# Gate arithmetic of the HGRN2 forget path moved into ScalarE activations, and softmax normalisation in the NSA units batched with its clamp rearranged

A Trainium2 kernel in Tile, reviewed for correctness before it was run.

## The reference

~~~python
import jax, jax.numpy as jnp
from jax import lax
import numpy as np
D_MODEL = 1024
BATCH = 1
SEQ = 1024
DEPTH = 1
HG_HEADS = 8
HG_DK = 128
HG_DV = D_MODEL // HG_HEADS
HG_KW = HG_HEADS * HG_DK
HG_VW = HG_HEADS * HG_DV
HG_CHUNK = 64
NSA_HEADS = 16
NSA_KV_HEADS = 4
NSA_GROUP = NSA_HEADS // NSA_KV_HEADS
NSA_DIM = 64
NSA_QW = NSA_HEADS * NSA_DIM
NSA_KVW = NSA_KV_HEADS * NSA_DIM
CMP_LEN = 32
CMP_STRIDE = 16
CMP_HIDDEN = 256
SEL_BLOCK = 64
SEL_TOPN = 8
SEL_FORCE = 1000.0
WINDOW = 512
NSA_Q_BLOCK = 32
ROPE_THETA = 10000.0
D_FF = ((8 * D_MODEL + 3 * 256 - 1) // (3 * 256)) * 256
DN_ALPHA = (2.0 * DEPTH) ** 0.25
DN_BETA = (8.0 * DEPTH) ** -0.25
LN_EPS = 1e-5
RMS_EPS = 1e-6
IN_SIZES = (HG_KW, HG_KW, HG_VW, HG_VW,
            NSA_QW, NSA_KVW, NSA_KVW, NSA_KVW, NSA_KVW, NSA_KVW, NSA_KVW,
            3 * NSA_HEADS, D_MODEL, D_MODEL)
IN_SPLITS = tuple(int(v) for v in np.cumsum(IN_SIZES)[:-1])
N_IN = int(sum(IN_SIZES))
kernel_name = 'hybrid_hgrn2_nsa_deepnorm_block'
def layer_norm(x, g, b):
    x = x.astype(jnp.float32)
    mu = jnp.mean(x, -1, keepdims=True)
    var = jnp.mean(jnp.square(x - mu), -1, keepdims=True)
    return (x - mu) * lax.rsqrt(var + LN_EPS) * g.astype(jnp.float32) + b.astype(jnp.float32)
def rope(x, positions):
    half = x.shape[-1] // 2
    inv_freq = ROPE_THETA ** (-jnp.arange(half, dtype=jnp.float32) / half)
    ang = positions.astype(jnp.float32)[..., None] * inv_freq
    cos = jnp.cos(ang)[:, :, None, :]
    sin = jnp.sin(ang)[:, :, None, :]
    x = x.astype(jnp.float32)
    x1, x2 = x[..., :half], x[..., half:]
    return jnp.concatenate([x1 * cos - x2 * sin, x2 * cos + x1 * sin], -1)
def masked_softmax(s, mask):
    s = jnp.where(mask, s, -1e30)
    m = jnp.max(s, -1, keepdims=True)
    e = jnp.where(mask, jnp.exp(s - m), 0.0)
    return e / jnp.maximum(jnp.sum(e, -1, keepdims=True), 1e-30)
def overlap_matrix(n_cmp, n_blk):
    cs = np.arange(n_cmp)[:, None] * CMP_STRIDE
    bs = np.arange(n_blk)[None, :] * SEL_BLOCK
    ov = np.minimum(cs + CMP_LEN, bs + SEL_BLOCK) - np.maximum(cs, bs)
    return (np.clip(ov, 0, None) / CMP_LEN).astype(np.float32)
def hgrn2_mix(q, f_logit, i, g, lb, norm_g):
    f32 = jnp.float32
    B, S, _ = q.shape
    H, C = HG_HEADS, HG_CHUNK
    nc = S // C
    def heads(t, d):
        return t.astype(f32).reshape(B, nc, C, H, d).transpose(0, 3, 1, 2, 4)
    f = lb + (1.0 - lb) * jax.nn.sigmoid(f_logit.astype(f32))
    q_h = heads(q, HG_DK)
    k_h = heads(1.0 - f, HG_DK)
    v_h = heads(i, HG_DV)
    b = jnp.cumsum(heads(jnp.log(f), HG_DK), axis=3)
    b_last = b[:, :, :, -1:, :]
    q_dec = q_h * jnp.exp(b)
    k_inv = k_h * jnp.exp(-b)
    k_end = k_h * jnp.exp(b_last - b)
    causal = jnp.tril(jnp.ones((C, C), dtype=bool))
    attn = jnp.where(causal, jnp.einsum('bhntk,bhnsk->bhnts', q_dec, k_inv), 0.0)
    o_intra = jnp.einsum('bhnts,bhnsv->bhntv', attn, v_h)
    def step(state, xs):
        qd, ke, v, decay = xs
        o = jnp.einsum('bhtk,bhkv->bhtv', qd, state)
        state = decay[..., None] * state + jnp.einsum('bhsk,bhsv->bhkv', ke, v)
        return state, o
    xs = (jnp.moveaxis(q_dec, 2, 0), jnp.moveaxis(k_end, 2, 0), jnp.moveaxis(v_h, 2, 0),
          jnp.moveaxis(jnp.exp(b_last[:, :, :, 0, :]), 2, 0))
    state0 = jnp.zeros((B, H, HG_DK, HG_DV), f32)
    _, o_inter = lax.scan(step, state0, xs)
    o = o_intra + jnp.moveaxis(o_inter, 0, 2)
    o = o.transpose(0, 2, 3, 1, 4).reshape(B, S, H, HG_DV)
    o = o * lax.rsqrt(jnp.mean(jnp.square(o), -1, keepdims=True) + RMS_EPS) * norm_g.astype(f32)
    return o.reshape(B, S, HG_VW) * jax.nn.silu(g.astype(f32))
def compress(t, pos_emb, w1, b1, w2, b2):
    B, S, H, d = t.shape
    n_cmp = (S - CMP_LEN) // CMP_STRIDE + 1
    idx = np.arange(n_cmp)[:, None] * CMP_STRIDE + np.arange(CMP_LEN)[None, :]
    blk = t[:, idx] + pos_emb[None, None, :, None, :]
    blk = blk.transpose(0, 1, 3, 2, 4).reshape(B, n_cmp, H, CMP_LEN * d)
    hdn = jax.nn.silu(blk @ w1 + b1)
    return hdn @ w2 + b2
def nsa_mix(q, k_cmp, v_cmp, k_sel, v_sel, k_win, v_win, gates):
    f32 = jnp.float32
    B, S = q.shape[:2]
    KV, G, D, QB = NSA_KV_HEADS, NSA_GROUP, NSA_DIM, NSA_Q_BLOCK
    n_blk = S // SEL_BLOCK
    top_n = min(SEL_TOPN, n_blk)
    n_cmp = k_cmp.shape[1]
    cmp_end = jnp.asarray(np.arange(n_cmp) * CMP_STRIDE + CMP_LEN - 1)
    overlap = jnp.asarray(overlap_matrix(n_cmp, n_blk))
    scale = D ** -0.5
    ks_blk = k_sel.reshape(B, n_blk, SEL_BLOCK, KV, D).transpose(0, 3, 1, 2, 4)
    vs_blk = v_sel.reshape(B, n_blk, SEL_BLOCK, KV, D).transpose(0, 3, 1, 2, 4)
    kw_pad = jnp.pad(k_win, ((0, 0), (WINDOW, 0), (0, 0), (0, 0)))
    vw_pad = jnp.pad(v_win, ((0, 0), (WINDOW, 0), (0, 0), (0, 0)))
    gates = jax.nn.sigmoid(gates.astype(f32)).reshape(B, S, 3, KV, G)
    b_idx = jnp.arange(B)[:, None, None, None]
    h_idx = jnp.arange(KV)[None, :, None, None]
    blk_ids = jnp.arange(n_blk)
    sub_pos = jnp.arange(SEL_BLOCK)
    def one_block(i):
        q0 = i * QB
        t = q0 + jnp.arange(QB)
        qb = lax.dynamic_slice_in_dim(q, q0, QB, 1).reshape(B, QB, KV, G, D)
        s_c = jnp.einsum('bqhgd,bnhd->bhgqn', qb, k_cmp) * scale
        p_c = masked_softmax(s_c, cmp_end[None, :] <= t[:, None])
        o_c = jnp.einsum('bhgqn,bnhd->bqhgd', p_c, v_cmp)
        imp = jnp.einsum('bhgqn,nk->bhqk', p_c, overlap)
        cur = t // SEL_BLOCK
        blk_ok = blk_ids[None, :] <= cur[:, None]
        forced = ((blk_ids[None, :] == 0) | (blk_ids[None, :] == cur[:, None])
                  | (blk_ids[None, :] == cur[:, None] - 1))
        score = jnp.where(blk_ok, imp + SEL_FORCE * forced, -1.0)
        _, sel = lax.top_k(score, top_n)
        sel_ok = sel <= cur[None, None, :, None]
        k_g = ks_blk[b_idx, h_idx, sel].reshape(B, KV, QB, top_n * SEL_BLOCK, D)
        v_g = vs_blk[b_idx, h_idx, sel].reshape(B, KV, QB, top_n * SEL_BLOCK, D)
        key_pos = sel[..., None] * SEL_BLOCK + sub_pos
        mask_s = (sel_ok[..., None] & (key_pos <= t[None, None, :, None, None])
                  ).reshape(B, KV, QB, top_n * SEL_BLOCK)
        s_s = jnp.einsum('bqhgd,bhqmd->bhgqm', qb, k_g) * scale
        p_s = masked_softmax(s_s, mask_s[:, :, None])
        o_s = jnp.einsum('bhgqm,bhqmd->bqhgd', p_s, v_g)
        k_wb = lax.dynamic_slice_in_dim(kw_pad, q0, WINDOW + QB, 1)
        v_wb = lax.dynamic_slice_in_dim(vw_pad, q0, WINDOW + QB, 1)
        w_pos = q0 - WINDOW + jnp.arange(WINDOW + QB)
        mask_w = ((w_pos[None, :] >= 0) & (w_pos[None, :] <= t[:, None])
                  & (w_pos[None, :] > t[:, None] - WINDOW))
        s_w = jnp.einsum('bqhgd,bkhd->bhgqk', qb, k_wb) * scale
        p_w = masked_softmax(s_w, mask_w)
        o_w = jnp.einsum('bhgqk,bkhd->bqhgd', p_w, v_wb)
        g = lax.dynamic_slice_in_dim(gates, q0, QB, 1)
        o = (g[:, :, 0, :, :, None] * o_c + g[:, :, 1, :, :, None] * o_s
             + g[:, :, 2, :, :, None] * o_w)
        return o.reshape(B, QB, NSA_QW)
    out = lax.map(one_block, jnp.arange(S // QB))
    return out.transpose(1, 0, 2, 3).reshape(B, S, NSA_QW)
def setup_inputs(seed: int = 0) -> dict:
    key = jax.random.key(seed)
    ks = jax.random.split(key, 32)
    n = lambda k, shape: jax.random.normal(k, shape, jnp.float32)
    L = DEPTH
    cin = CMP_LEN * NSA_DIM
    return {
        'x': n(ks[0], (BATCH, SEQ, D_MODEL)),
        'positions': jnp.broadcast_to(jnp.arange(SEQ, dtype=jnp.int32), (BATCH, SEQ)),
        'w_in': n(ks[1], (L, D_MODEL, N_IN)) * D_MODEL ** -0.5,
        'hg_lb_logits': n(ks[2], (DEPTH + 1, HG_KW)) * 0.5,
        'hg_norm_g': 1.0 + 0.02 * n(ks[3], (L, HG_DV)),
        'cmp_k_pos': 0.02 * n(ks[4], (L, CMP_LEN, NSA_DIM)),
        'cmp_k_w1': n(ks[5], (L, cin, CMP_HIDDEN)) * cin ** -0.5,
        'cmp_k_b1': 0.01 * n(ks[6], (L, CMP_HIDDEN)),
        'cmp_k_w2': n(ks[7], (L, CMP_HIDDEN, NSA_DIM)) * CMP_HIDDEN ** -0.5,
        'cmp_k_b2': 0.01 * n(ks[8], (L, NSA_DIM)),
        'cmp_v_pos': 0.02 * n(ks[9], (L, CMP_LEN, NSA_DIM)),
        'cmp_v_w1': n(ks[10], (L, cin, CMP_HIDDEN)) * cin ** -0.5,
        'cmp_v_b1': 0.01 * n(ks[11], (L, CMP_HIDDEN)),
        'cmp_v_w2': n(ks[12], (L, CMP_HIDDEN, NSA_DIM)) * CMP_HIDDEN ** -0.5,
        'cmp_v_b2': 0.01 * n(ks[13], (L, NSA_DIM)),
        'w_up_hg': n(ks[14], (L, HG_VW, D_MODEL)) * HG_VW ** -0.5,
        'w_up_nsa': n(ks[15], (L, NSA_QW, D_MODEL)) * NSA_QW ** -0.5,
        'w_o': n(ks[16], (L, D_MODEL, D_MODEL)) * (D_MODEL ** -0.5 * DN_BETA),
        'ln1_g': 1.0 + 0.02 * n(ks[17], (L, D_MODEL)),
        'ln1_b': 0.02 * n(ks[18], (L, D_MODEL)),
        'w_ffn_gate': n(ks[19], (L, D_MODEL, D_FF)) * D_MODEL ** -0.5,
        'w_ffn_up': n(ks[20], (L, D_MODEL, D_FF)) * D_MODEL ** -0.5,
        'w_ffn_down': n(ks[21], (L, D_FF, D_MODEL)) * (D_FF ** -0.5 * DN_BETA),
        'ln2_g': 1.0 + 0.02 * n(ks[22], (L, D_MODEL)),
        'ln2_b': 0.02 * n(ks[23], (L, D_MODEL)),
    }
def reference(x, positions, w_in, hg_lb_logits, hg_norm_g,
              cmp_k_pos, cmp_k_w1, cmp_k_b1, cmp_k_w2, cmp_k_b2,
              cmp_v_pos, cmp_v_w1, cmp_v_b1, cmp_v_w2, cmp_v_b2,
              w_up_hg, w_up_nsa, w_o, ln1_g, ln1_b,
              w_ffn_gate, w_ffn_up, w_ffn_down, ln2_g, ln2_b):
    f32 = jnp.float32
    B, S, _ = x.shape
    lb_table = jnp.cumsum(jax.nn.softmax(hg_lb_logits.astype(f32), axis=0), axis=0)
    def kv_heads(t):
        return t.astype(f32).reshape(B, S, NSA_KV_HEADS, NSA_DIM)
    h = x
    for l in range(DEPTH):
        proj = jnp.einsum('bsd,dc->bsc', h, w_in[l])
        (hg_q, hg_f, hg_i, hg_g, nsa_q, k_c, v_c, k_s, v_s, k_w, v_w,
         nsa_gate, gate_a, gate_b) = jnp.split(proj, IN_SPLITS, axis=-1)
        a = hgrn2_mix(hg_q, hg_f, hg_i, hg_g, lb_table[l], hg_norm_g[l])
        q = rope(nsa_q.reshape(B, S, NSA_HEADS, NSA_DIM), positions)
        k_cmp = compress(rope(kv_heads(k_c), positions), cmp_k_pos[l], cmp_k_w1[l],
                         cmp_k_b1[l], cmp_k_w2[l], cmp_k_b2[l])
        v_cmp = compress(kv_heads(v_c), cmp_v_pos[l], cmp_v_w1[l],
                         cmp_v_b1[l], cmp_v_w2[l], cmp_v_b2[l])
        b_out = nsa_mix(q, k_cmp, v_cmp,
                        rope(kv_heads(k_s), positions), kv_heads(v_s),
                        rope(kv_heads(k_w), positions), kv_heads(v_w), nsa_gate)
        a_d = a @ w_up_hg[l]
        b_d = b_out @ w_up_nsa[l]
        merged = (jax.nn.sigmoid(gate_a.astype(f32)) * a_d
                  + jax.nn.sigmoid(gate_b.astype(f32)) * b_d)
        mix = merged @ w_o[l]
        h = layer_norm(DN_ALPHA * h + mix, ln1_g[l], ln1_b[l]).astype(x.dtype)
        ffn = (jax.nn.silu(h @ w_ffn_gate[l]) * (h @ w_ffn_up[l])) @ w_ffn_down[l]
        h = layer_norm(DN_ALPHA * h + ffn, ln2_g[l], ln2_b[l]).astype(x.dtype)
    return h
_first_inputs = setup_inputs
def setup_inputs(seed=0):
    import zlib
    import numpy as np
    out = dict(_first_inputs(seed))
    spreads = {}
    factors = {'hg_norm_g': 23.112,
     'cmp_k_pos': 85.567,
     'cmp_k_w1': 4.995,
     'cmp_k_b1': 200.0,
     'cmp_k_w2': 5.037,
     'cmp_k_b2': 200.0,
     'cmp_v_pos': 45.93,
     'cmp_v_b1': 200.0,
     'cmp_v_b2': 50.582,
     'ln1_g': 2.759,
     'ln1_b': 2.787,
     'ln2_g': 22.54,
     'ln2_b': 23.199}
    for name, (base, spread) in spreads.items():
        noise = np.random.default_rng([zlib.crc32(name.encode()), seed]).standard_normal(out[name].shape)
        drawn = base * np.exp(spread * noise) if base else spread * noise
        out[name] = __import__('jax').numpy.asarray(drawn.astype(out[name].dtype))
    for name, factor in factors.items():
        out[name] = (out[name] * factor).astype(out[name].dtype)
    return out
_drawn_inputs = setup_inputs
def setup_inputs(seed=0):
    import zlib
    import numpy as np
    out = dict(_drawn_inputs(seed))
    spreads = {}
    factors = {'cmp_k_b1': 4.081, 'cmp_k_b2': 8.0, 'ln2_g': 2.827, 'ln2_b': 2.827}
    for name, (base, spread) in spreads.items():
        noise = np.random.default_rng([zlib.crc32(name.encode()), seed]).standard_normal(out[name].shape)
        drawn = base * np.exp(spread * noise) if base else spread * noise
        out[name] = __import__('jax').numpy.asarray(drawn.astype(out[name].dtype))
    for name, factor in factors.items():
        out[name] = (out[name] * factor).astype(out[name].dtype)
    return out
~~~

## The kernel before

This version passed the check below.

Parts that the change does not touch are left out, as marked.

~~~python
import itertools
import math
from contextlib import ExitStack, nullcontext
import numpy as np
import concourse.bass as bass
import concourse.tile as tile
from concourse import mybir
F32 = mybir.dt.float32
F32R = mybir.dt.float32r
I32 = mybir.dt.int32
AF = mybir.ActivationFunctionType
OP = mybir.AluOpType
AX = mybir.AxisListType
S = 1024
D = 1024
KT = D // 128
ST = S // 128
KV = 4
G = 4
HD = 64
HH = 8
FF = 2816
FT = FF // 128
ALPHA = 2.0 ** 0.25
NEG = -1e30
LN_EPS = 1e-5
RMS_EPS = 1e-6
FORCE = 1000.0
EARLY = 10
TWO_PI = 2.0 * math.pi
A_ID, A_ON, A_IF, A_HF, A_N = 0, 128, 192, 193, 195
C_WB = 0
C_CB = C_WB + 128
C_CM = C_WB + 640
C_FB = C_CM + 120
C_RS = C_FB + 128
C_HM = C_RS + 256
C_N = C_HM + 128
def constant_tables():
# ... lines 40 to 44 left out
    a[:, A_IF] = np.tile((10000.0 ** (-np.arange(32) / 32)).astype(np.float32), 4)
# ... lines 46 to 65 left out
OFF = dict(zip(
# ... lines 67 to 85 left out
PAIR_COLS, PAIRS, SINGLE_COLS = column_order()
SINGLES = {n: 8 * j for j, n in enumerate(("hq", "hf", "hg", "ga", "gb"))}
def body(tc, xT, xS, pos, csa, csb, wA, wB, wG, lbl, normg, kpos, kw1, kb1, kw2, kb2, vpos, vw1, vb1,
# ... lines 89 to 115 left out
    with ctx:
        const = ctx.enter_context(tc.tile_pool(name="const", bufs=1))
        dram = ctx.enter_context(tc.tile_pool(name="dram", bufs=1, space=bass.MemoryType.DRAM))
        ca = const.tile([128, A_N], F32, name="ca")
        ident = ca[:, A_ID:A_ID + 128]
        powc = const.tile([128, 1], F32, name="powc")
        nc.vector.memset(powc, -0.5)
        Qd = dram.tile([KV, 4, 128, S], F32, name="Qd")
        Kd = dram.tile([2, 4, 128, S], F32, name="Kd")
        Vd = dram.tile([8, 128, ST, 128], F32, name="Vd")
        Rd = dram.tile([2, 2, 128, 2, 512], F32, name="Rd")
        Id = dram.tile([HH, 128, ST, 128], F32, name="Id")
        Gd = dram.tile([2, 8, 128, S], F32, name="Gd")
        Md = dram.tile([8, 128, S], F32, name="Md")
        Ad = dram.tile([8, 128, S], F32, name="Ad")
        Bd = dram.tile([KV, G, HD, S], F32, name="Bd")
        Bf = Bd.rearrange("k g d s -> (k g d) s")
        Hd = dram.tile([ST, 128, D], F32, name="Hd")
        Td = dram.tile([FT, 128, S], F32, name="Td")
        Sd = dram.tile([EARLY, 128, 512], F32, name="Sd")
        pk = ExitStack()
        kc_ = pk.enter_context(tc.tile_pool(name="kc_", bufs=1))
        gates = kc_.tile([128, ST, 48], F32, name="gates")
        KC = kc_.tile([128, 2, KV * 64], F32R, name="KC")
        VC = kc_.tile([128, KV, 128], F32R, name="VC")
        px = ExitStack()
        xp = px.enter_context(tc.tile_pool(name="xp", bufs=1, side="right"))
        xh = xp.tile([128, KT, S], F32R, name="xh")
        xl = xp.tile([128, KT, S], F32R, name="xl")
        def chunk(pool, src, n, e1="act", e2="dve", raw=2):
            w = pool.tile([128, KT, n], F32, name="w", bufs=raw)
            dma(w, src)
            h = pool.tile([128, KT, n], F32R, name="wh")
            l = pool.tile([128, KT, n], F32R, name="wl")
# ... lines 150 to 159 left out
        def token_rows(pool, name, w, s2):
            h, l = w
            p = pool.tile([128, 2, 256], F32, name=name)
# ... lines 163 to 169 left out
        with p0:
            wpa = pw.enter_context(tc.tile_pool(name="wpa", bufs=2, side="right"))
            a0 = p0.enter_context(tc.tile_pool(name="a0", bufs=1))
            a2 = p0.enter_context(tc.tile_pool(name="a2", bufs=2))
            ps0 = p0.enter_context(tc.tile_pool(name="ps0", bufs=2, space=bass.MemoryType.PSUM))
            cosT = a0.tile([128, S], F32, name="cosT")
            sinT = a0.tile([128, S], F32, name="sinT")
            pt = a0.tile([128, S], I32, name="pt", tag="krt0")
            x0x = ExitStack()
            x0 = x0x.enter_context(tc.tile_pool(name="x0", bufs=1))
            src = wA[PAIRS["vc", 0]]
            w0 = [wpa.tile([128, KT, 256], d, name=n) for d, n in ((F32, "w"), (F32R, "wh"), (F32R, "wl"))]
# ... lines 182 to 184 left out
            def rows(k, c=slice(0, S)):
                if k not in xr:
                    xr[k] = x0.tile([128, S], F32, name="xr", bufs=7)
# ... lines 188 to 201 left out
            ang = a0.tile([128, S], F32, name="ang", tag="krt1")
            kk = a2.tile([128, S], F32, name="kk", tag="vt", bufs=1)
# ... lines 204 to 222 left out
            def rope(name, i, sink):
                w = pair(name, i)
                for half in range(2):
                    sl = slice(half * 512, half * 512 + 512)
                    pa = ps0.tile([128, 512], F32, name="pa", bufs=2)
                    pb = ps0.tile([128, 512], F32, name="pb", bufs=2)
                    proj_T(pa, w, half)
                    proj_T(pb, w, half, 128)
                    t = [a2.tile([128, 512], F32, name=f"rt{j}") for j in range(4)]
# ... lines 232 to 238 left out
            def halves(y1, y2):
                r = [a2.tile([128, 512], F32R, name=f"rh{j}") for j in range(4)]
# ... lines 241 to 243 left out
            def sink_q(kv):
# ... lines 245 to 248 left out
                return f
            def sink_k(br):
                def f(half, y1, y2):
                    sl = slice(half * 512, half * 512 + 512)
# ... lines 253 to 255 left out
            krt = [a0.tile([128, 2, 8, 64], F32, name=f"krt{j}", tag=f"krt{j}") for j in range(2)]
# ... lines 257 to 270 left out
            CM = [dict(posT=kpos, w1=kw1, b1=kb1, w2=kw2, b2=kb2), dict(posT=vpos, w1=vw1, b1=vb1, w2=vw2, b2=vb2)]
            def compress_begin(kind):
                C = CM[kind]
                C["pt"] = a0.tile([128, 16], F32, name="cpos")
                nc.sync.dma_start(C["pt"], C["posT"])
                C["w2s"] = a0.tile([128, 2, 128], F32, name="w2s")
                nc.sync.dma_start(C["w2s"], C["w2"])
                C["b1s"] = a0.tile([128, 2], F32, name="b1s")
                nc.sync.dma_start(C["b1s"], C["b1"])
                C["hps"] = [ps0.tile([128, KV, 66], F32, name=f"hps{j}") for j in range(2)]
            def compress_keys(kind):
                C = CM[kind]
                kr = c0.tile([128, KV, 512], F32, name="kr")
# ... lines 284 to 292 left out
                kh = c0.tile([128, KV, 8, 68], F32R, name="kh")
                kl = c0.tile([128, KV, 8, 68], F32R, name="kl")
# ... lines 295 to 301 left out
            def compress_hidden(kind, a):
                C = CM[kind]
# ... lines 304 to 311 left out
            def compress_end(kind):
                C = CM[kind]
                w2s, b1s, hps = C["w2s"], C["b1s"], C["hps"]
                hid = a0.tile([128, 2, KV * 64], F32, name="hid")
                for j in range(2):
                    sg = a0.tile([128, KV * 64], F32, name="sg")
# ... lines 318 to 323 left out
                if kind == 0:
                    b2s = a0.tile([128, 1], F32, name="b2s")
                    for rep in range(2):
                        nc.sync.dma_start(b2s[64 * rep:64 * rep + 64], C["b2"])
                    pk = ps0.tile([128, KV * 64], F32, name="hps0")
                    for j in range(2):
                        nc.tensor.matmul(pk, w2s[:, j], hid[:, j], start=j == 0, stop=j == 1)
                    kc = a0.tile([128, KV * 64], F32, name="kcf")
                    nc.scalar.activation(kc, pk, AF.Identity, bias=b2s)
                    split(KC[:, 0], KC[:, 1], kc)
                else:
                    b2r = a0.tile([1, 64], F32, name="b2r")
                    nc.sync.dma_start(b2r, C["b2"].rearrange("d a -> a d"))
                    pv = ps0.tile([64, KV, 64], F32, name="hps0")
# ... lines 338 to 343 left out
                    vf = a0.tile([64, KV, 64], F32, name="vcf")
# ... lines 345 to 347 left out
            c0 = p0.enter_context(tc.tile_pool(name="c0", bufs=1))
# ... lines 349 to 352 left out
            def sink_v(br):
                def f(s2, p):
                    vt = a2.tile([128, KV, 2, 128], F32R, name="vt", tag="vt", bufs=1)
# ... lines 356 to 360 left out
            def gate_chunk():
                w = wpa.tile([128, KT, 128], F32, name="wg", tag="w")
                dma(w, wG)
                h = wpa.tile([128, KT, 128], F32R, name="wgh", tag="wh")
                l = wpa.tile([128, KT, 128], F32R, name="wgl", tag="wl")
                split(h, l, w)
                gT = a2.tile([48, S], F32, name="gT", tag="vt", bufs=1)
                for half in range(2):
                    p = ps0.tile([128, 512], F32, name="pa", bufs=2)
                    proj_T(p, (h, l), half)
                    nc.scalar.activation(gT[:, half * 512:half * 512 + 512], p[:48], AF.Tanh, scale=0.5)
                gp = ps0.tile([128, ST, 48], F32, name="pb", bufs=2)
                for st in range(ST):
                    nc.tensor.transpose(gp[:, st], gT[:, st * 128:st * 128 + 128], ident[:48, :48])
                nc.vector.tensor_scalar(gates, gp, 0.5, 0.5, op0=OP.mult, op1=OP.add)
            for half in range(2):
                for j, nm in ((0, "pa"), (1, "pb")):
                    pa = ps0.tile([128, 512], F32, name=nm, bufs=2)
# ... lines 379 to 401 left out
        if "a0" in dbg:
            for n, src in (("gates", gates), ("KC", KC), ("VC", VC), ("Qd", Qd), ("Kd", Kd), ("Vd", Vd),
                           ("Id", Id)):
                t = src
                nc.sync.dma_start(dbg[n], t if t.dtype == F32 else t.bitcast(F32))
            px.close()
            return
        p1 = ExitStack()
        t1 = p1.enter_context(tc.tile_pool(name="t1", bufs=1))
        cs = t1.tile([128, C_N], F32, name="cs")
        dma(cs, csb)
        psp = p1.enter_context(tc.tile_pool(name="psp", bufs=2, space=bass.MemoryType.PSUM))
        pss = p1.enter_context(tc.tile_pool(name="pss", bufs=2, space=bass.MemoryType.PSUM))
        pst = p1.enter_context(tc.tile_pool(name="pst", bufs=2, space=bass.MemoryType.PSUM))
        psv = p1.enter_context(tc.tile_pool(name="psv", bufs=1, space=bass.MemoryType.PSUM))
        psh = p1.enter_context(tc.tile_pool(name="psh", bufs=1, space=bass.MemoryType.PSUM))
# ... lines 418 to 420 left out
        itp = pi.enter_context(tc.tile_pool(name="itp", bufs=2))
        def recurrence_values(i):
            w = pair("hi", i)
            for s2 in range(0, ST, 2):
                p = token_rows(psp, "pj", w, s2)
                it = itp.tile([128, 2, 2, 128], F32, name="it")
# ... lines 427 to 431 left out
        H = {}
        def begin_recurrence():
            h1 = H["h1"] = p1h.enter_context(tc.tile_pool(name="h1", bufs=1))
            H["w"] = px.enter_context(tc.tile_pool(name="wpb", bufs=2, side="right"))
            lb = h1.tile([128, HH], F32, name="lb")
            lb1 = h1.tile([128, HH], F32, name="lb1")
            lbm = h1.tile([128, HH], F32, name="lbm")
            lg = h1.tile([128, 2, HH], F32, name="lg")
            lt = h1.tile([128, 2, HH], F32, name="lt")
            ng = h1.tile([128, 1], F32, name="ng")
            nc.sync.dma_start(lg, lbl)
            nc.sync.dma_start(ng, normg)
            nc.vector.tensor_tensor(lt[:, 0], lg[:, 0], lg[:, 1], op=OP.max)
            for j in range(2):
                nc.vector.tensor_tensor(lg[:, j], lg[:, j], lt[:, 0], op=OP.subtract)
            nc.scalar.activation(lg, lg, AF.Exp)
            nc.vector.tensor_tensor(lt[:, 0], lg[:, 0], lg[:, 1], op=OP.add)
            nc.vector.reciprocal(lt[:, 1], lt[:, 0])
            nc.vector.tensor_tensor(lb, lg[:, 0], lt[:, 1], op=OP.mult)
            nc.vector.tensor_scalar(lb1, lb, -0.5, 0.5, op0=OP.mult, op1=OP.add)
            nc.vector.tensor_tensor(lbm, lb, lb1, op=OP.add)
            nc.vector.tensor_scalar(ng, ng, 0.5, None, op0=OP.mult)
            hmi = cs[:, C_HM:C_HM + 128].bitcast(I32)
            at = h1.tile([128, 4, 128], F32, name="at")
            nc.vector.memset(at, 0.0)
            H.update(lb1=lb1, lbm=lbm, ng=ng, hmi=hmi, at=at)
        def forget(h, T):
            h1 = H["h1"]
            W = single("hf", h)
            for half in range(2):
                p = psp.tile([128, 512], F32, name="pj")
                proj_T(p, W, half)
                f = T["f", half] = h1.tile([128, 512], F32, name="f", bufs=4)
                nc.scalar.activation(f, p, AF.Tanh, scale=0.5)
                yield
            i = None
            for half in (1, 0):
                f = T["f", half]
                with (tc.issue_after(i.ins) if i is not None else nullcontext()):
                    i = nc.vector.tensor_scalar(f, f, H["lb1"][:, h:h + 1], H["lbm"][:, h:h + 1],
                                                op0=OP.mult, op1=OP.add)
            with tc.high_priority(offset=400):
                for half in range(2):
                    b = T["b", half] = h1.tile([128, 512], F32, name="b", bufs=2)
                    nc.scalar.activation(b, T["f", half], AF.Ln)
            for half in range(2):
                f, b = T["f", half], T["b", half]
                nc.vector.tensor_scalar(f, f, -1.0, 1.0, op0=OP.mult, op1=OP.add)
# ... lines 480 to 482 left out
        def query(h, T):
            h1 = H["h1"]
            W = single("hq", h)
            for half in range(2):
                eb = T["eb", half] = h1.tile([128, 512], F32, name="eb", bufs=2)
                nc.scalar.activation(eb, T["b", half], AF.Exp)
                p = psp.tile([128, 512], F32, name="pj")
                proj_T(p, W, half)
                qd = T["qd", half] = h1.tile([128, 512], F32, name="qd", bufs=2)
                nc.vector.tensor_tensor(qd, p, eb, op=OP.mult)
                yield
        def output_gate(h, T):
            h1 = H["h1"]
            W = single("hg", h)
            for half in range(2):
                p = psp.tile([128, 512], F32, name="pj")
                proj_T(p, W, half)
                sg = h1.tile([128, 512], F32, name="sg")
                T["g", half] = h1.tile([128, 512], F32, name="g", bufs=2)
                nc.scalar.activation(sg, p, AF.Tanh, scale=0.5)
                nc.vector.scalar_tensor_tensor(T["g", half], sg, 1.0, p, op0=OP.add, op1=OP.mult)
                yield
        def states(h, half, T):
            h1, hmi, at = H["h1"], H["hmi"], H["at"]
            f, b, eb, qd, vi = T["f", half], T["b", half], T["eb", half], T["qd", half], T["vi"]
            ki = h1.tile([128, 512], F32, name="ki", bufs=1)
            nc.scalar.activation(ki, b, AF.Exp, scale=-1.0)
            b3 = b.rearrange("p (c t) -> p c t", t=64)
            ke = h1.tile([128, 512], F32, name="ke")
            nc.gpsimd.tensor_tensor(ke.rearrange("p (c t) -> p c t", t=64),
                                    b3[:, :, 63:64].to_broadcast([128, 8, 64]), b3, op=OP.subtract)
            nc.scalar.activation(ke, ke, AF.Exp)
            nc.gpsimd.tensor_tensor(ke, ke, f, op=OP.mult)
            nc.gpsimd.tensor_tensor(ki, ki, f, op=OP.mult)
            S_ = T["S", half] = [T["st"]]
            for p0_ in (0, 2):
                hps = psh.tile([128, 512], F32, name="hps")
# ... lines 520 to 525 left out
                kt_ = h1.tile([128, 2, 256], F32, name="kt", bufs=1)
                for e in range(2):
                    nc.scalar.activation(kt_[:, e], hps[:, 256:], AF.Copy, scale=ca[:, A_HF + e:A_HF + e + 1])
                for j in range(2):
                    nc.vector.copy_predicated(at[:, p0_ + j], hmi, hps[:, 128 * j:128 * j + 128])
                hb = psh.tile([128, 512], F32, name="hb", tag="hps")
                for q in range(4):
# ... lines 533 to 535 left out
                for q in range(4):
                    t0 = p0_ * 128 + q * 64
                    sn = h1.tile([128, 128], F32, name="st", bufs=9)
# ... lines 539 to 542 left out
        def outputs(h, half, T):
            h1, at = H["h1"], H["at"]
            qd, vi, S_ = T["qd", half], T["vi"], T["S", half]
            o = T["o", half] = h1.tile([128, 512], F32, name="o", tag="f", bufs=4)
            pot = psh.tile([128, 512], F32, name="pot", tag="hps")
            last = T["end"]
            for pr in range(4):
                c = slice(pr * 128, pr * 128 + 128)
                with tc.issue_after(last.ins):
                    nc.tensor.matmul(pot[:, c], vi[:, half * 4 + pr], at[:, pr], start=True, stop=False)
                for e in range(2):
                    t = slice(pr * 128 + e * 64, pr * 128 + e * 64 + 64)
                    last = nc.tensor.matmul(pot[:, t], S_[2 * pr + e], qd[:, t], start=False, stop=e == 1)
            nc.scalar.copy(o, pot)
            o2 = h1.tile([128, 512], F32, name="o2", tag="ki", bufs=1)
            nc.scalar.activation(o2, pot, AF.Square)
            hr = psh.tile([128, 512], F32, name="hps")
# ... lines 560 to 563 left out
            nc.vector.tensor_scalar(r4, hr[:, :4], 1.0 / 128, RMS_EPS, op0=OP.mult, op1=OP.add)
            nc.gpsimd.tensor_tensor(r4, r4, powc.to_broadcast([128, 4]), op=OP.pow)
        def finish(h, T):
            for half in range(2):
                p = psp.tile([128, 512], F32, name="pj")
# ... lines 569 to 576 left out
        def begin_states(h, T):
            h1 = H["h1"]
            vi = T["vi"] = h1.tile([128, ST, 128], F32, name="vi")
            dma(vi, Id[h])
            T["st"] = h1.tile([128, 128], F32, name="st", bufs=9)
            nc.vector.memset(T["st"], 0.0)
            T["rs"] = h1.tile([128, 8], F32, name="rs", bufs=2)
        def recurrences():
            Ts = [{} for _ in range(HH)]
            later = {}
            def at(n, fn, *a):
                later.setdefault(n, []).append((fn, a))
            for h in range(HH):
# ... lines 590 to 597 left out
            for h in range(HH):
                T = Ts[h]
                for _ in itertools.chain(forget(h, T), query(h, T), mixing_gate(0, h), output_gate(h, T),
                                         mixing_gate(1, h)):
                    for fn, a in later.pop(n, ()):
                        with tc.high_priority(offset=800):
                            fn(*a)
                    yield
                    n += 1
            for n in sorted(later):
                for fn, a in later[n]:
                    with tc.high_priority(offset=800):
                        fn(*a)
        def mixing_gate(which, i):
            w = single("ga" if which == 0 else "gb", i)
            for half in range(2):
                p = psp.tile([128, 512], F32, name="pj")
                proj_T(p, w, half)
                sg = H["h1"].tile([128, 512], F32, name="sgo", tag="sg")
                nc.scalar.activation(sg, p, AF.Tanh, scale=0.5)
                dmo(Gd[which, i, :, half * 512:half * 512 + 512], sg)
                yield
        def load_kv(kv):
            r = {}
            for br in range(2):
                t = t1.tile([128, 2, S + 64 * br], F32R, name=f"K{br}")
                for rep in range(2):
                    for j in range(2):
                        o = 64 * rep + 32 * j
                        dma(t[o:o + 32, :, :S], Kd[br, j::2, 32 * kv:32 * kv + 32].rearrange("c d s -> d c s"))
                r["k", br] = t
                t = t1.tile([128, ST, 128], F32R, name=f"V{br}")
                dma(t, Vd[br * 4 + kv])
                r["v", br] = t
            return r
        def unit(kv, qt, KV_):
            Q = t1.tile([128, G, 128], F32R, name="Q", bufs=2)
            for c in range(4):
                dma(Q[32 * c:32 * c + 32],
                    Qd[kv, c, :, qt * 128:qt * 128 + 128].rearrange("(g d) s -> d g s", g=G))
            gt = lambda br: gates[:, qt, br * 16 + kv * 4:br * 16 + kv * 4 + 4]
            kw = KV_["k", 1]
            copy("pool", kw[:, :, 128 * qt + 128:128 * qt + 192], KC[:, :, kv * 64:kv * 64 + 64])
            pc = t1.tile([128, G, 64], F32, name="pc", bufs=2)
            sm = t1.tile([128, 8, G], F32, name="sm", bufs=2)
            bb = None
            def branch(br):
                if br == 0 or qt < 4:
                    k0, nk = 0, 128 * (qt + 1)
                else:
                    k0, nk = 128 * (qt - 4), 640
                nx = nk + 64 * br
                npc = 1 if nx <= 512 else 2
                wx = nx // npc
                mb = None
                if br == 0 and bb is not None:
                    mb = t1.tile([128, 512], F32, name="mb")
                    b0 = (nk - wx) // 64
                    nc.gpsimd.tensor_tensor(
                        mb[:, :wx].rearrange("p (b s) -> p b s", s=64),
                        cs[:, C_CB + 512 - wx:C_CB + 512].rearrange("p (b s) -> p b s", s=64),
                        bb[:, b0:b0 + wx // 64, None].to_broadcast([128, wx // 64, 64]), op=OP.add)
                mx = t1.tile([128, G, 2], F32, name="mx", bufs=2)
                Pt = t1.tile([128, G, S if br == 0 else 640], F32, name=f"P{br}")
                den, c = sm[:, 2 + 2 * br], sm[:, 3 + 2 * br]
                for g in range(G):
                    P = Pt[:, g]
                    for pi in range(npc):
                        ps = pss.tile([128, 512], F32, name="sc")
                        ks = slice(k0 + pi * wx, k0 + pi * wx + wx)
                        for c_ in range(2):
                            nc.tensor.matmul(ps[:, :wx], Q[:, g], KV_["k", br][:, c_, ks],
                                             start=c_ == 0, stop=c_ == 1)
                        w = wx
                        if br == 1 and pi == npc - 1:
                            w -= 64
                            nc.vector.tensor_tensor(pc[:, g], ps[:, w:wx],
                                                    cs[:, C_CM + 56 - 8 * qt:C_CM + 120 - 8 * qt], op=OP.add)
                        po = P[:, pi * wx:pi * wx + w]
                        pi_ = ps[:, :w]
                        if br == 1 and qt >= 4:
                            m = cs[:, C_WB + pi * wx:C_WB + pi * wx + w]
                        elif br == 1 or bb is None:
                            m = cs[:, C_CB + 512 - nk + pi * wx:C_CB + 512 - nk + pi * wx + w]
                        elif pi == npc - 1:
                            m = mb[:, :w]
                        else:
                            m = bb[:, :w // 64, None].to_broadcast([128, w // 64, 64])
                            po = po.rearrange("p (b s) -> p b s", s=64)
                            pi_ = pi_.rearrange("p (b s) -> p b s", s=64)
                        nc.vector.tensor_tensor_reduce(po, pi_, m, -0.125, mx[:, g, 0:1] if pi else -3.0 * NEG,
                                                       op0=OP.add, op1=OP.min, accum_out=mx[:, g, pi:pi + 1])
                    nc.scalar.activation(P[:, :nk], P[:, :nk], AF.Exp, scale=-1.0, bias=mx[:, g, npc - 1:npc],
                                         accum_out=den[:, g:g + 1])
                    cg = c[:, g:g + 1]
                    nc.vector.tensor_scalar(cg, den[:, g:g + 1], 1e-30, None, op0=OP.max)
                    nc.vector.reciprocal(cg, cg)
                    nc.vector.tensor_tensor(cg, cg, gt(1 + br)[:, g:g + 1], op=OP.mult)
                    if g == G - 1:
                        nc.scalar.activation(P[:, :nk], P[:, :nk], AF.Copy, scale=cg)
                    else:
                        nc.gpsimd.tensor_tensor(P[:, :nk], P[:, :nk], cg.to_broadcast([128, nk]), op=OP.mult)
                return Pt, k0 // 128, nk // 128
            def turned(src, n):
                pt = pst.tile([128, 512], F32, name="pt")
# ... lines 703 to 705 left out
            pv = psv.tile([128, 512], F32, name="pv")
            Pw, kw0, nw = branch(1)
            nc.vector.tensor_reduce(sm[:, 0], pc, op=OP.max, axis=AX.X)
            nc.vector.tensor_tensor(pc, pc, sm[:, 0, :, None].to_broadcast([128, G, 64]), op=OP.subtract)
            nc.scalar.activation(pc, pc, AF.Exp, scale=0.125)
            if qt == 0:
                nc.vector.scalar_tensor_tensor(pc, cs[:, None, C_CM + 56:C_CM + 120].to_broadcast([128, G, 64]),
                                               -1.0, pc, op0=OP.is_ge, op1=OP.mult)
            nc.vector.tensor_reduce(sm[:, 1], pc, op=OP.add, axis=AX.X)
            nc.vector.tensor_scalar(sm[:, 1], sm[:, 1], 1e-30, None, op0=OP.max)
            nc.vector.reciprocal(sm[:, 1], sm[:, 1])
            nc.vector.tensor_tensor(pc, pc, sm[:, 1, :, None].to_broadcast([128, G, 64]), op=OP.mult)
            if qt >= 4:
                im = t1.tile([128, 4, 16], F32, name="im", bufs=1)
                pg = t1.tile([128, 64], F32, name="pg", bufs=1)
                nc.vector.tensor_reduce(pg, pc.rearrange("p g n -> p n g"), op=OP.add, axis=AX.X)
                p4 = pg.rearrange("p (k j) -> p k j", j=4)
                nc.vector.tensor_reduce(im[:, 0], p4[:, :, :3], op=OP.add, axis=AX.X)
# ... lines 724 to 728 left out
                t8 = t1.tile([128, 10], F32, name="t8", bufs=2)
                nc.vector.max(t8[:, :8], im[:, 0])
                thr, cnt = t8[:, 7:8], t8[:, 8:9]
                nc.vector.tensor_scalar(im[:, 1], im[:, 0], thr, None, op0=OP.is_gt)
# ... lines 733 to 738 left out
                bb = t1.tile([128, 16], F32, name="bb", bufs=2)
                nc.vector.tensor_scalar(bb, im[:, 1], -NEG, NEG, op0=OP.mult, op1=OP.add)
            nc.gpsimd.tensor_tensor(pc, pc, gt(0)[:, :, None].to_broadcast([128, G, 64]), op=OP.mult)
            Psl, _, ns = branch(0)
            tiles = [(Pw[:, :, j * 128:j * 128 + 128], KV_["v", 1][:, kw0 + j]) for j in range(nw)]
            tiles += [(Psl[:, :, j * 128:j * 128 + 128], KV_["v", 0][:, j]) for j in range(ns)]
            for i, (src, v) in enumerate(tiles):
                ph = t1.tile([128, 512], F32R, name="ph", bufs=2)
                pl = t1.tile([128, 512], F32R, name="pl", bufs=2)
# ... lines 748 to 750 left out
                if i == nw - 1:
                    pt = turned(pc, 64)
                    ph = t1.tile([128, 512], F32R, name="ph", bufs=2)
                    split(ph[:64], ph[64:], pt)
                    nc.tensor.matmul(pv, VC[:, kv], ph, start=False, stop=False)
            ob = t1.tile([64, 512], F32, name="ob")
# ... lines 757 to 775 left out
        def tiles_of(qt):
            return qt + 1 + min(qt + 1, 5)
        U = {}
        pu = ExitStack()
        def begin_up():
            U["wq"] = pu.enter_context(tc.tile_pool(name="wq", bufs=2, side="right"))
            U["sg"] = pu.enter_context(tc.tile_pool(name="sg_", bufs=2, side="right"))
            U["ab"] = [pu.enter_context(tc.tile_pool(name=f"ab{n}", bufs=n, side="right")) for n in (5, 3)]
            U["a"] = [load_split(k, Ad[k], ('pool', 'dve')[k % 2]) for k in range(KT)]
        def load_split(k, src, e):
            r = U["sg"].tile([128, S], F32, name="abr")
            dma(r, src)
            t = U["ab"][k // 5].tile([128, 2, S], F32R, name="ab")
            split(t[:, 0], t[:, 1], r, "act", e)
            return t[:, 0], t[:, 1]
        def up(pool, name, w, A, half):
            p = pool.tile([128, 512], F32, name=name)
# ... lines 793 to 796 left out
        def up_a(m):
            w = chunk(U["wq"], wuh[m], 128, "act", "pool")
            for half in range(2):
                sl = slice(half * 512, half * 512 + 512)
                gt_ = U["sg"].tile([128, 512], F32, name="gt")
                dma(gt_, Gd[0, m, :, sl])
                p = up(psp, "pj", w, U["a"], half)
                t = U["sg"].tile([128, 512], F32, name="mg")
# ... lines 805 to 808 left out
        KV_ = None
# ... lines 810 to 812 left out
        for kv, qt in units:
            if qt == ST - 1:
                KV_ = load_kv(kv)
# ... lines 816 to 833 left out
        mt = p2.enter_context(tc.tile_pool(name="mt", bufs=1))
        p3 = ExitStack()
        mtb = p3.enter_context(tc.tile_pool(name="mtb", bufs=1))
        w3 = p3.enter_context(tc.tile_pool(name="w3", bufs=1))
        psx = ExitStack()
        ps3 = psx.enter_context(tc.tile_pool(name="ps3", bufs=2, space=bass.MemoryType.PSUM))
        ps2x = ExitStack()
        ps2 = ps2x.enter_context(tc.tile_pool(name="ps2", bufs=4, space=bass.MemoryType.PSUM))
        mh = [[p.tile([128, KT, 512], F32R, name=n) for n in ("mA", "mB")] for p in (mt, mtb)]
        U["b"] = [load_split(k, Bf[k * 128:k * 128 + 128], "dve") for k in range(KT)]
        for m in range(KT):
            w = chunk(U["wq"], wun[m], 128)
            for half in range(2):
                sl = slice(half * 512, half * 512 + 512)
                gt_ = U["sg"].tile([128, 512], F32, name="gt")
                dma(gt_, Gd[1, m, :, sl])
                m1 = U["sg"].tile([128, 512], F32, name="m1", bufs=1)
                dma(m1, Md[m, :, sl])
                p = up(ps2, "p2", w, U["b"], half)
                t = U["sg"].tile([128, 512], F32, name="mg")
# ... lines 854 to 859 left out
        hx = p2.enter_context(tc.tile_pool(name="hx", bufs=1, side="right"))
        ac1 = p2.enter_context(tc.tile_pool(name="ac1", bufs=1, side="right"))
        accp = p3.enter_context(tc.tile_pool(name="accp", bufs=1, side="right"))
        acc = accp.tile([128, ST, D], F32, name="acc")
        n3 = p3.enter_context(tc.tile_pool(name="n3", bufs=2, side="right"))
        ps2x.close()
        psg = pz.enter_context(tc.tile_pool(name="psg", bufs=2, space=bass.MemoryType.PSUM, side="right"))
        B11 = hx.tile([128, 2, 4, 512], F32R, name="B11")
        B21 = hx.tile([128, 2, 4, 512], F32R, name="B21")
        def norm(y, gb, pool, store=None):
            halves = [slice(0, 512), slice(512, D)]
            st6 = pool.tile([128, 2, 6], F32, name="st6")
            for j, cc in enumerate(halves):
                nc.vector.bn_stats(st6[:, j], y[:, cc])
            mv = pool.tile([128, 2], F32, name="mv")
            nc.vector.bn_aggr(mv, st6)
            rs = pool.tile([128, 1], F32, name="rs")
            nc.vector.tensor_scalar(rs, mv[:, 1:2], LN_EPS, None, op0=OP.add)
            nc.gpsimd.tensor_tensor(rs, rs, powc, op=OP.pow)
            if store is None:
                mb = pool.tile([128, 1], F32, name="mb")
# ... lines 881 to 891 left out
        def out_projection(st, c, cc, W):
            half, j = st // 4, st % 4
            xr = n3.tile([128, 512], F32, name="xr", bufs=3)
            dma(xr, xS[st, :, cc])
            p = ps3.tile([128, 512], F32, name="p3")
# ... lines 897 to 901 left out
        def first_norm(st):
            half, j = st // 4, st % 4
            if st == 4:
                late["raw"] = mt.tile([128, KT, 512], F32, name="raw1", tag="mA")
                late["B22"] = mt.tile([128, 2, 4, 512], F32R, name="B22", tag="mB")
# ... lines 907 to 909 left out
            for c in range(2):
                p = ps3.tile([128, 512], F32, name="pt3")
# ... lines 912 to 924 left out
        g1 = n3.tile([128, 2 * D], F32, name="g1", bufs=1)
        dma(g1, ln1.to_broadcast([128, 2 * D]))
        def out_weights(c):
            W = []
            for k in range(KT):
                r = w3.tile([128, 512], F32, name="wor", bufs=2)
                dma(r, wo[c, :, k])
                w = w3.tile([128, 2, 512], F32R, name="wo", bufs=8)
# ... lines 933 to 935 left out
        for half, c in ((0, 0), (0, 1), (1, 1), (1, 0)):
            if (half, c) != (1, 1):
                W = out_weights(c)
# ... lines 939 to 944 left out
        tx = p2.enter_context(tc.tile_pool(name="tx", bufs=1))
        ac2 = p2.enter_context(tc.tile_pool(name="ac2", bufs=1, side="right"))
        psd = pz.enter_context(tc.tile_pool(name="psd", bufs=2, space=bass.MemoryType.PSUM))
        T1, T2, T3, T4 = [tx.tile([128, 2, 4, 512], F32R, name=f"T{n}") for n in range(1, 5)]
        raw1, B22 = late["raw"], late["B22"]
        def activation_sums(kp):
            ks = slice(2 * kp, 2 * kp + 2)
            b12, b22 = raw1[:, ks], raw1[:, 4 + 2 * kp:6 + 2 * kp]
            t = [ac2.tile([128, 2, 512], F32, name="ac", bufs=6) for _ in range(4)]
# ... lines 954 to 965 left out
        def put(W, n, x, pool, bufs, e):
            t = W[n] = pool.tile([128, 2, 4, 128], F32R, name="ac", bufs=bufs)
            split(t[:, 0], t[:, 1], x, "act", e)
        def weights_first(src, f, i):
            r = (ac1, ac2)[i % 2].tile([128, KT, 256], F32, name="wf")
            dma(r[:, :, :128], src[f][:, :, :128])
            W = {}
# ... lines 973 to 975 left out
        def weight_sums(src, f, i, early):
            r = (ac1, ac2)[i % 2].tile([128, KT, 256], F32, name="wf")
            dma(r, src[f])
            a11, a12, a21, a22 = r[:, :4, :128], r[:, 4:, :128], r[:, :4, 128:], r[:, 4:, 128:]
            W = {}
            def total(a, b, op):
                t = ac2.tile([128, 4, 128], F32, name="su", bufs=3)
# ... lines 983 to 1003 left out
        class Unit:
            def __init__(self, W, sink, s1=None):
                self.W, self.sink, self.s1 = W, sink, s1
            def first(self):
                W = self.W
                self.a = psg.tile([128, 512], F32, name="pa")
                product(self.a, W["A11"], B11, True)
                self.s1 = ac2.tile([128, 512], F32, name="s1", bufs=2)
# ... lines 1012 to 1015 left out
            def sixth(self):
                b = psg.tile([128, 512], F32, name="pb")
                product(b, self.W["S2"], T2, True)
                self.u2 = ac2.tile([128, 512], F32, name="u2", bufs=2)
                nc.vector.tensor_tensor(self.u2, b, self.s1, op=OP.add)
            def seventh(self):
                self.c = psd.tile([128, 512], F32, name="pc")
                product(self.c, self.W["S3"], T3, True)
                self.u3 = ac2.tile([128, 512], F32, name="u3")
                nc.vector.tensor_tensor(self.u3, self.c, self.u2, op=OP.add)
            def fifth(self):
                self.d = psd.tile([128, 512], F32, name="pd")
# ... lines 1028 to 1039 left out
        G_ = {}
        def kept_gate(f, m, half):
            return G_["early"] if "tg" not in G_ else G_["tg"][:, 4 * (f % 2) + 2 * m + half]
        def gate_sink(f):
            def sink(m, half, ps, u):
                if "tg" not in G_:
                    G_["early"] = ac2.tile([128, 512], F32, name="u2", bufs=2)
# ... lines 1047 to 1050 left out
                th = ac2.tile([128, 512], F32, name="th", bufs=2)
# ... lines 1052 to 1054 left out
        def up_sink(f):
            def sink(m, half, ps, u):
                t = kept_gate(f, m, half)
                if u is not None:
                    th = ac2.tile([128, 512], F32, name="th", bufs=2)
# ... lines 1060 to 1074 left out
        G_["tg"] = mt.tile([128, 8, 512], F32, name="tg", tag="mA")
        ahead = {}
        for i in range(FT):
            early = i < EARLY
            W = weight_sums(*source(i), early)
            u = Unit(W, sink_of(i))
            if early:
                u.s1 = ac2.tile([128, 512], F32, name="s1", bufs=2)
# ... lines 1083 to 1086 left out
            if i == FT - 1:
                r = (ac1, ac2)[FT % 2].tile([128, 2, D], F32, name="wf")
                dma(r, wfd[0:2].rearrange("f p d -> p f d"))
                for f in range(2):
                    t = ac2.tile([128, 512], F32, name="su", bufs=3)
                    dma(t, Td[f, :, :512])
                    a = ac1.tile([128, 2, 512], F32R, name="ac", bufs=4)
# ... lines 1094 to 1096 left out
                    w = [ac2.tile([128, 2, 512], F32R, name="ac", bufs=6) for _ in range(2)]
# ... lines 1098 to 1111 left out
        def down_banks():
            return [[(psg, psd)[st // 2].tile([128, 512], F32, name=("pa", "pb", "pc", "pd")[2 * (st // 2) + c])
# ... lines 1114 to 1119 left out
        a5 = pz.enter_context(tc.tile_pool(name="a5", bufs=2, side="right"))
        n4 = pz.enter_context(tc.tile_pool(name="n4", bufs=2))
        LAST = 5
        g2 = n4.tile([128, 2 * D], F32, name="g2", bufs=1)
        for half in range(2):
            sl = slice(half * 512, half * 512 + 512)
            ps = down_banks() if half else banks
            y = [n4.tile([128, D], F32, name="y", bufs=4) for _ in range(4)]
            kept = {}
            for f in range(0 if half else 2, FT):
                r = a5.tile([128, D], F32, name="wr", bufs=3)
                dma(r, wfd[f])
                wd = a5.tile([128, 2, D], F32R, name="wd", bufs=LAST + 2)
                split(wd[:, 0], wd[:, 1], r)
                t = a5.tile([128, 512], F32, name="tr", bufs=3)
                dma(t, Td[f, :, sl])
                act = a5.tile([128, 2, 512], F32R, name="act", bufs=LAST + 2)
# ... lines 1137 to 1192 left out
NAMES = ["xT", "xS", "pos", "csa", "csb", "wA", "wB", "wG", "lbl", "normg", "kpos", "kw1", "kb1", "kw2",
         "kb2", "vpos", "vw1", "vb1", "vw2", "vb2", "wuh", "wun", "wo", "ln1", "wfg", "wfu", "wfd", "ln2"]
def kernel(**inputs):
# ... lines 1196 to 1200 left out
    for n in NAMES:
        arrays[f"in_{n}_dram"] = arr[n]
        args.append(nc.dram_tensor(f"in_{n}_dram", arr[n].shape, mybir.dt.from_np(arr[n].dtype),
                                   kind="ExternalInput").ap())
    args.append(nc.dram_tensor("out_0_dram", (1, S, D), F32, kind="ExternalOutput").ap())
# ... lines 1206 to 1210 left out
~~~

## The change

The change takes small VectorE instructions off the hot path. The forget gate's affine map is folded into the scale and bias of the `Ln` activation, and `1 - f` comes straight from the tanh through an `Identity` activation with two new per-head columns, `lb2` and `lbn`. In the attention branches the reciprocal and the gate product are done for two heads at once. The lower clamp on each softmax sum becomes an upper clamp of 1e30 on its reciprocal, fused with the following multiply, for the compressed branch as well.

~~~diff
--- before.py
+++ after.py
@@ -449,13 +449,17 @@
             nc.vector.reciprocal(lt[:, 1], lt[:, 0])
             nc.vector.tensor_tensor(lb, lg[:, 0], lt[:, 1], op=OP.mult)
             nc.vector.tensor_scalar(lb1, lb, -0.5, 0.5, op0=OP.mult, op1=OP.add)
             nc.vector.tensor_tensor(lbm, lb, lb1, op=OP.add)
+            lb2 = h1.tile([128, HH], F32, name="lb2")
+            lbn = h1.tile([128, HH], F32, name="lbn")
+            nc.vector.tensor_scalar(lb2, lbm, -1.0, 1.0, op0=OP.mult, op1=OP.add)
+            nc.vector.tensor_scalar(lbn, lb1, -1.0, None, op0=OP.mult)
             nc.vector.tensor_scalar(ng, ng, 0.5, None, op0=OP.mult)
             hmi = cs[:, C_HM:C_HM + 128].bitcast(I32)
             at = h1.tile([128, 4, 128], F32, name="at")
             nc.vector.memset(at, 0.0)
-            H.update(lb1=lb1, lbm=lbm, ng=ng, hmi=hmi, at=at)
+            H.update(lb1=lb1, lbm=lbm, lb2=lb2, lbn=lbn, ng=ng, hmi=hmi, at=at)
         def forget(h, T):
             h1 = H["h1"]
             W = single("hf", h)
             for half in range(2):
@@ -463,21 +467,16 @@
                 proj_T(p, W, half)
                 f = T["f", half] = h1.tile([128, 512], F32, name="f", bufs=4)
                 nc.scalar.activation(f, p, AF.Tanh, scale=0.5)
                 yield
-            i = None
-            for half in (1, 0):
-                f = T["f", half]
-                with (tc.issue_after(i.ins) if i is not None else nullcontext()):
-                    i = nc.vector.tensor_scalar(f, f, H["lb1"][:, h:h + 1], H["lbm"][:, h:h + 1],
-                                                op0=OP.mult, op1=OP.add)
             with tc.high_priority(offset=400):
                 for half in range(2):
                     b = T["b", half] = h1.tile([128, 512], F32, name="b", bufs=2)
-                    nc.scalar.activation(b, T["f", half], AF.Ln)
+                    nc.scalar.activation(b, T["f", half], AF.Ln, scale=H["lb1"][:, h:h + 1],
+                                         bias=H["lbm"][:, h:h + 1])
             for half in range(2):
                 f, b = T["f", half], T["b", half]
-                nc.vector.tensor_scalar(f, f, -1.0, 1.0, op0=OP.mult, op1=OP.add)
+                nc.scalar.activation(f, f, AF.Identity, scale=H["lbn"][:, h:h + 1], bias=H["lb2"][:, h:h + 1])
                 for j in range(2):
                     bj = b[:, 256 * j:256 * j + 256]
                     nc.vector.tensor_tensor_scan(bj, cs[:, C_RS:C_RS + 256], bj, 0.0, op0=OP.mult, op1=OP.add)
         def query(h, T):
@@ -688,16 +687,20 @@
                         nc.vector.tensor_tensor_reduce(po, pi_, m, -0.125, mx[:, g, 0:1] if pi else -3.0 * NEG,
                                                        op0=OP.add, op1=OP.min, accum_out=mx[:, g, pi:pi + 1])
                     nc.scalar.activation(P[:, :nk], P[:, :nk], AF.Exp, scale=-1.0, bias=mx[:, g, npc - 1:npc],
                                          accum_out=den[:, g:g + 1])
-                    cg = c[:, g:g + 1]
-                    nc.vector.tensor_scalar(cg, den[:, g:g + 1], 1e-30, None, op0=OP.max)
-                    nc.vector.reciprocal(cg, cg)
-                    nc.vector.tensor_tensor(cg, cg, gt(1 + br)[:, g:g + 1], op=OP.mult)
-                    if g == G - 1:
-                        nc.scalar.activation(P[:, :nk], P[:, :nk], AF.Copy, scale=cg)
-                    else:
-                        nc.gpsimd.tensor_tensor(P[:, :nk], P[:, :nk], cg.to_broadcast([128, nk]), op=OP.mult)
+                    if g % 2 == 0:
+                        continue
+                    c2 = c[:, g - 1:g + 1]
+                    nc.vector.reciprocal(c2, den[:, g - 1:g + 1])
+                    nc.vector.scalar_tensor_tensor(c2, c2, 1e30, gt(1 + br)[:, g - 1:g + 1],
+                                                   op0=OP.min, op1=OP.mult)
+                    for i in (g - 1, g):
+                        P, cg = Pt[:, i, :nk], c[:, i:i + 1]
+                        if i == G - 1:
+                            nc.scalar.activation(P, P, AF.Copy, scale=cg)
+                        else:
+                            nc.gpsimd.tensor_tensor(P, P, cg.to_broadcast([128, nk]), op=OP.mult)
                 return Pt, k0 // 128, nk // 128
             def turned(src, n):
                 pt = pst.tile([128, 512], F32, name="pt")
                 for g in range(G):
@@ -711,11 +714,11 @@
             if qt == 0:
                 nc.vector.scalar_tensor_tensor(pc, cs[:, None, C_CM + 56:C_CM + 120].to_broadcast([128, G, 64]),
                                                -1.0, pc, op0=OP.is_ge, op1=OP.mult)
             nc.vector.tensor_reduce(sm[:, 1], pc, op=OP.add, axis=AX.X)
-            nc.vector.tensor_scalar(sm[:, 1], sm[:, 1], 1e-30, None, op0=OP.max)
             nc.vector.reciprocal(sm[:, 1], sm[:, 1])
-            nc.vector.tensor_tensor(pc, pc, sm[:, 1, :, None].to_broadcast([128, G, 64]), op=OP.mult)
+            nc.vector.scalar_tensor_tensor(pc, sm[:, 1, :, None].to_broadcast([128, G, 64]), 1e30, pc,
+                                           op0=OP.min, op1=OP.mult)
             if qt >= 4:
                 im = t1.tile([128, 4, 16], F32, name="im", bufs=1)
                 pg = t1.tile([128, 64], F32, name="pg", bufs=1)
                 nc.vector.tensor_reduce(pg, pc.rearrange("p g n -> p n g"), op=OP.add, axis=AX.X)
~~~

## The check

The check is the build for the chip, then a run in the instruction-level simulator with its race detector on. The run must end, and the outputs must be finite and agree with the reference within bounds. The ways it can end:

A. it passes
B. a data race: two accesses to the same memory (SBUF, PSUM or DRAM) that nothing orders, a PSUM bank conflict among them
C. a semaphore race: a wait that different increments can meet, or an increment or clear that is not ordered with a wait and can change what the wait sees
D. deadlock or hang: instructions wait on each other for ever, whether the build finds the cycle, the simulator stops, or the run times out
E. NaN or inf turns up in an output or on the way
F. wrong values: finite, but they differ from the reference by more than the check allows
G. a read of memory that was never written or still holds another tile's data, or an access out of bounds
H. the build refuses the kernel: no space, an operand or instruction that the hardware rules do not allow, or a check of the builder such as low-precision accumulation
I. the chip stops the program with an error

## The review, before the run

**Compressed softmax normalisation (least trust).** The old code ran `tensor_scalar(sm[:, 1], sm[:, 1], 1e-30, None, op0=OP.max)` before `reciprocal`. The new code takes the reciprocal of the raw sum and clamps afterwards, with `1e30, pc, op0=OP.min, op1=OP.mult`.

The question is whether the sum can be zero.
- At `qt == 0` the code multiplies `pc` by a 0/1 mask, `cs[..., C_CM + 56:C_CM + 120] >= -1.0`.
- Compressed block n ends at token 16n + 31, so rows 0 to 30 of the first query tile see no block. The table's construction is not shown, but its shift of 8 columns per `qt` (8 × 16 = 128 tokens) agrees with this.
- On those rows every score is about -1e30. Subtracting the row maximum gives 0, exp gives 1, and the mask makes all 64 entries 0.
- `tensor_reduce(sm[:, 1], pc, op=OP.add)` is therefore exactly 0 for 31 rows × 4 heads, in each of the four `qt == 0` units.

`nc.vector.reciprocal(sm[:, 1], sm[:, 1])` then computes 1/0 = inf and writes it to SBUF. The next instruction repairs it: min(inf, 1e30) = 1e30, and 1e30 × 0 = 0. The final output would be finite and equal to the old one. An inf still appears as an instruction result, so a simulator that requires finite intermediates stops there. If it tests only the outputs, the version passes.

**Branch softmax.** The same removal is harmless here.
- `P` holds -0.125(s + m), `mx` its running minimum, and the exponent is `-P + mx`, so the largest term is exp(0) = 1.
- Every row has its own key in the window and its own block in the selection. `den` is at least 1 and its reciprocal is finite.

**Pairing of heads.**
- At g = 1 and 3, `den[:, g - 1:g + 1]` covers columns written by the two preceding `accum_out` writes, so nothing unwritten is read.
- `continue` skips only the normalisation. Both `P` slices of each pair are scaled afterwards, and head 3 still uses ScalarE.
- The inner `P` and `cg` rebindings do no harm, because `P = Pt[:, g]` is set again on each trip.
- `sc` PSUM tiles are released by the reduction as before. `Pt` and `sm` keep their tags and slot counts. Tile orders the accesses.

**Forget gate algebra.**
- f = lb1·t + lbm. `lb2` = 1 - lbm and `lbn` = -lb1, so `Identity` gives 1 - f.
- `Ln` reads the raw tanh before `Identity` overwrites `f`. Both are on ScalarE, and Tile tracks the write after the read.
- The Trainium skill's "ScalarE: Activation LUTs" page allows per-partition pointers for both scale and bias, applied as one fused multiply-add. `[128, 1]` slices fit.
- f lies between lb and 1, with lb a positive softmax value, so `Ln` stays finite. Rounding changes are near 1e-7 absolute.

**Ordering and slots.** The removed `issue_after` ordered two independent VectorE instructions on different tiles. Tiles `f` and `b` keep their first-write order and counts. No manual semaphore is involved.

**Space.** `lb2` and `lbn` are 8 fp32 each, 64 bytes per partition in total. The live pools look close to the SBUF limit, but an overflow by so little is unlikely.

**Selection.** For rows with a nonzero sum, min with 1e30 changes nothing and the product is the same. `imp` and the top-8 threshold do not move.

Chances: A 0.31, B 0.01, C 0.01, D 0.02, E 0.59, F 0.02, G 0.01, H 0.03, I 0.00.

Forecast: E

## The result

The version produced NaN or inf.

~~~text
NonfiniteError: sm_4723 has 7936 nonfinite elements, 24.21875%
~~~

## The repair

A later version passed the same check. Against the failing version:

~~~diff
--- before.py
+++ after.py
@@ -709,18 +709,20 @@
             pv = psv.tile([128, 512], F32, name="pv")
             Pw, kw0, nw = branch(1)
             nc.vector.tensor_reduce(sm[:, 0], pc, op=OP.max, axis=AX.X)
             nc.vector.tensor_tensor(pc, pc, sm[:, 0, :, None].to_broadcast([128, G, 64]), op=OP.subtract)
             nc.scalar.activation(pc, pc, AF.Exp, scale=0.125)
             if qt == 0:
                 nc.vector.scalar_tensor_tensor(pc, cs[:, None, C_CM + 56:C_CM + 120].to_broadcast([128, G, 64]),
                                                -1.0, pc, op0=OP.is_ge, op1=OP.mult)
             nc.vector.tensor_reduce(sm[:, 1], pc, op=OP.add, axis=AX.X)
+            if qt == 0:
+                nc.vector.tensor_scalar(sm[:, 1], sm[:, 1], 1e-30, None, op0=OP.max)
             nc.vector.reciprocal(sm[:, 1], sm[:, 1])
             nc.vector.scalar_tensor_tensor(pc, sm[:, 1, :, None].to_broadcast([128, G, 64]), 1e30, pc,
                                            op0=OP.min, op1=OP.mult)
             if qt >= 4:
                 im = t1.tile([128, 4, 16], F32, name="im", bufs=1)
                 pg = t1.tile([128, 64], F32, name="pg", bufs=1)
                 nc.vector.tensor_reduce(pg, pc.rearrange("p g n -> p n g"), op=OP.add, axis=AX.X)
                 p4 = pg.rearrange("p (k j) -> p k j", j=4)
                 nc.vector.tensor_reduce(im[:, 0], p4[:, :, :3], op=OP.add, axis=AX.X)
~~~

## Why

**The fault.** The compressed branch lost its lower clamp before the reciprocal. After the change, these lines run in sequence:

- `nc.vector.tensor_reduce(sm[:, 1], pc, op=OP.add, axis=AX.X)`
- `nc.vector.reciprocal(sm[:, 1], sm[:, 1])`
- `nc.vector.scalar_tensor_tensor(pc, sm[:, 1, :, None].to_broadcast([128, G, 64]), 1e30, pc, op0=OP.min, op1=OP.mult)`

The bound moved from the divisor to the quotient, one instruction after the division. A bound on the quotient can keep the final product finite, but it cannot keep the reciprocal's own result finite.

**Where the sum is zero.** The reference lets row t see compressed block n only if 16n + 31 <= t, so rows 0 to 30 see none. These 31 rows all lie in the first query tile. There the kernel multiplies `pc` by a 0/1 mask under `if qt == 0:`, so every entry of those rows becomes 0. Their sum is exactly 0 for all four heads, and 1/0 is not finite.

**The message.** It reports 7936 elements, 24.21875%.
- 24.21875% is 31/128, the share of rows with no visible block.
- 7936 / 0.2421875 = 32768 = 128 × 256, and 7936 = 31 × 256.
- The tile itself is `[128, 8, G]`, only 32 elements per partition, and the reciprocal's result `sm[:, 1]` is 4 per partition.
- 256 per partition is G × 64 = 4 × 64, the size of the broadcast view of `sm[:, 1]`. In the printed lines, the other views of `sm` of that size are the broadcast of `sm[:, 0]`, the row maximum, which the change leaves alone, and `cg.to_broadcast([128, nk])` at `qt == 1`, where `nk` is 256 but `den` is at least 1.

The count therefore points at the operand of the new `scalar_tensor_tensor`. By that reading, the bad value was caught as it was fed to the instruction that would have clamped it.

**The repair.** `if qt == 0:` with `nc.vector.tensor_scalar(sm[:, 1], sm[:, 1], 1e-30, None, op0=OP.max)` restores the clamp ahead of the reciprocal. The zero sums become 1e-30, their reciprocal is about 1e30, and 1e30 × 0 is 0. This is a cure: the non-finite value is never made.

Limiting it to `qt == 0` is sound. For later tiles every row has t >= 128 and sees block 0, the row maximum belongs to a visible block, and its term is exp(0) = 1, so the sum is at least 1. With the clamp back, the remaining `1e30` with `op0=OP.min` has practically no effect.

**What has nothing to do with it.** The repair leaves the forget-gate folding, `lb2`, `lbn`, the pairing of heads and the unclamped `nc.vector.reciprocal(c2, den[:, g - 1:g + 1])` as they were, and the version passes. In that branch the largest exponent is 0, so `den` is at least 1.

**Not settled.** The message does not say whether the values are inf or NaN, nor which of the four KV heads `sm_4723` belongs to. That the check fires on the operand's read is inferred from the count. Whether the outputs would have been right had the run gone on is not run.

## On a chip

Probably only the checker objects: by the arithmetic of the code, an inf would be bounded by `op0=OP.min` to 1e30 and multiplied by a `pc` of 0, giving 0. This assumes that the Vector engine's reciprocal of 0 is +inf and that its min returns the finite operand, and nothing shown states either; if the result were NaN, the harm could reach the output.

## The review in hindsight

The review was right in cause and letter. The deciding step was to ask "whether the sum can be zero", and to answer it with 16n + 31, which gives "31 rows × 4 heads". It did not stop at the algebra that the bounded quotient gives the same product. The run's 31/128 confirms the row count.

It left 0.31 on A because it treated as open whether intermediates are tested, although way E of the check reads "in an output or on the way". Its phrase "an inf still appears as an instruction result, so a simulator that requires finite intermediates stops there" fits a check on the reciprocal's write. The count of 256 elements per row instead fits the broadcast operand of the following `scalar_tensor_tensor`. That is a detail of place and does not alter the forecast.

It also separated the harmless removal from the harmful one. Its bound that `den` is at least 1 agrees with the repair, which leaves that reciprocal unclamped.

## What to carry to other kernels

When a clamp moves from before a reciprocal to after it, the final value may be the same while the value between the two instructions is not finite, and this simulator stopped on such a value. For each sum that loses its clamp, find the rows where everything is masked and ask whether a multiplicative 0/1 mask makes the sum exactly 0. Where the subtracted row maximum belongs to a visible key, its term is exp(0) = 1; check that this holds for every row before dropping a clamp. In a non-finite report, factor the count and percentage: they can give both the affected rows and the shape of the operand view.
